# A change to a kernel

A Trainium2 kernel in Tile for eight cores. Each change is traced through the code before it is run; then its result is given, and at the end why.

## The inputs

From the reference program:

~~~python
D_MODEL = 1024
BATCH = 1
SEQ = 512
DEPTH = 1
HEAD_DIM = 64
N_Q_HEADS = D_MODEL // HEAD_DIM
N_KV_HEADS = N_Q_HEADS // 4
D_CONV = D_MODEL
CONV_WIDTH = 3
WINDOW = 128
BLOCK = 128
D_FF = ((8 * D_MODEL // 3 + 127) // 128) * 128
EPS = 1e-6
SPLITS = [D_CONV, D_CONV, D_CONV,
          N_Q_HEADS * HEAD_DIM, N_KV_HEADS * HEAD_DIM, N_KV_HEADS * HEAD_DIM,
          D_MODEL, D_MODEL]
D_IN = sum(SPLITS)
kernel_name = "hybrid_gated_conv_swa_encoder_block"
_drawn_inputs = setup_float32
def setup_float32(seed: int = 0) -> dict:
    key = jax.random.key(0)
    ks = jax.random.split(key, 16)
    nrm = jax.random.normal
    f32 = jnp.float32
    L, D = DEPTH, D_MODEL
    return {
        "x": nrm(ks[0], (BATCH, SEQ, D), f32),
        "c": nrm(ks[1], (BATCH, D), f32),
        "w_ada": nrm(ks[2], (L, D, 6 * D), f32) * (0.5 * D ** -0.5),
        "b_ada": nrm(ks[3], (L, 6 * D), f32) * 0.01,
        "norm1_gain": 1.0 + 0.02 * nrm(ks[4], (L, D), f32),
        "w_in": nrm(ks[5], (L, D, D_IN), f32) * D ** -0.5,
        "conv_w": nrm(ks[6], (L, CONV_WIDTH, D_CONV), f32) * CONV_WIDTH ** -0.5,
        "q_gain": 1.0 + 0.02 * nrm(ks[7], (L, HEAD_DIM), f32),
        "k_gain": 1.0 + 0.02 * nrm(ks[8], (L, HEAD_DIM), f32),
        "sink": 0.5 * nrm(ks[9], (L, N_Q_HEADS), f32),
        "w_o": nrm(ks[10], (L, D, D), f32) * D ** -0.5,
        "norm2_gain": 1.0 + 0.02 * nrm(ks[11], (L, D), f32),
        "w_up": nrm(ks[12], (L, D, 2 * D_FF), f32) * D ** -0.5,
        "ffn_conv_w": nrm(ks[13], (L, CONV_WIDTH, D_FF), f32) * CONV_WIDTH ** -0.5,
        "ffn_conv_b": 0.01 * nrm(ks[14], (L, D_FF), f32),
        "w_down": nrm(ks[15], (L, D_FF, D), f32) * D_FF ** -0.5,
    }
def setup_float32(seed=0):
    import zlib
    import numpy as np
    out = dict(_drawn_inputs(seed))
    spreads = {}
    factors = {'b_ada': 4.606,
     'norm1_gain': 7.692,
     'q_gain': 200.0,
     'k_gain': 200.0,
     'sink': 8.0,
     'norm2_gain': 64.0,
     'ffn_conv_b': 200.0}
    for name, (base, spread) in spreads.items():
        noise = np.random.default_rng([zlib.crc32(name.encode()), seed]).standard_normal(out[name].shape)
        drawn = base * np.exp(spread * noise) if base else spread * noise
        out[name] = __import__('jax').numpy.asarray(drawn.astype(out[name].dtype))
    for name, factor in factors.items():
        out[name] = (out[name] * factor).astype(out[name].dtype)
    return out
def setup_inputs():
    return {k: jnp.asarray(v).astype(jnp.bfloat16) for k, v in setup_float32(0).items()}
~~~

## The kernel

This version passes the check below.

~~~python
import numpy as np
import ml_dtypes
from concourse import mybir
import concourse.bass as bass
from concourse.libnrt import PhysicalAddress
from concourse.replica_groups import logical_to_physical_core_id
from concourse.kernels.custom_comms.operand import get_peer_info
ALL = ("core_a", "core_b", "hbm")
def input_shard_spec():
    return {
        "x": (None, ALL, None),
        "c": (None, ALL),
        "w_ada": (None, ALL, None),
        "conv_w": (None, None, ALL),
        "sink": (None, ALL),
        "ffn_conv_w": (None, None, ALL),
        "ffn_conv_b": (None, ALL),
    }
def kernel(tc, ins, outs):
    nc = tc.nc
    bf = mybir.dt.bfloat16
    f32 = mybir.dt.float32
    A = mybir.AluOpType
    F = mybir.ActivationFunctionType
    EPS = 1e-6
    G8 = [list(range(8))]
    x, w_ada, w_in = ins["x"][0], ins["w_ada"][0], ins["w_in"][0]
    w_o, w_up, w_down = ins["w_o"][0], ins["w_up"][0], ins["w_down"][0]
    out = outs[0][0]
    q = np.arange(128)[:, None]
    j = np.arange(384)[None, :]
    dist = np.abs(q + 128 - j)
    nd = np.where(dist <= 128, -dist.astype(np.float32), np.float32(-1e32))
    sel = np.zeros((128, 128), np.float32)
    sel[0:64, 0:64] = sel[0:64, 64:128] = np.eye(64)
    cst_d = nc.inline_tensor(np.concatenate([np.eye(128, dtype=np.float32), sel, nd], 1)[:, 128:].astype(ml_dtypes.bfloat16), name="cst")
    slopes = (2.0 ** (-8.0 * np.arange(1, 17) / 16)).astype(np.float32).reshape(8, 2)
    half = np.repeat([[1.0, 0.0], [0.0, 1.0]], 4, axis=0).astype(np.float32)
    sl_d = nc.inline_tensor(np.concatenate([slopes, half], 1), name="slopes")
    def after(inst, dep):
        tc.add_manual_dep(inst.ins, dep.ins.name,
                          mybir.DependencyInfo(mybir.DependencyClass.Sync, mybir.DependencyReason.DATA),
                          reason="keep the DMA queues free for the exchange")
    with tc.sbuf_pool(name="sb", bufs=1) as P, tc.psum_pool(name="ps", bufs=1) as PS, \
            tc.sbuf_pool(name="wk", bufs=2) as W:
        def bank(tag, shape=(128, 512), dt=f32):
            return PS.tile(list(shape), dt, name=tag, tag=tag, bufs={"mm": 3, "sc": 2, "pT": 1, "oT": 1, "sm": 1}[tag])
        xg = [P.tile([128, 8, 128], bf, name=f"xg{i}") for i in range(4)]
        mod1 = P.tile([128, 8, 16], f32, name="mod1")
        mod2 = P.tile([128, 8, 32], f32, name="mod2")
        zr = P.tile([128, 8, 128], bf, name="zr")
        hp = [P.tile([128, 8, 128], bf, name=f"hp{i}") for i in range(4)]
        sqr = P.tile([128, 8, 128], bf, name="sqr")
        actr = [P.tile([128, 8, 128], bf, name=f"actr{i}") for i in range(3)]
        fing = [P.tile([128, 8, 256], bf, name=f"fing{i}") for i in range(2)]
        xo = P.tile([128, 512], bf, name="xo")
        bufs = xg + [xo, mod1, mod2, zr, sqr] + hp + actr + fing
        with tc.collective(replica_groups=G8, sems=18, shared_outs=[b[:] for b in bufs]) as cc, \
                tc.manual_schedule():
            sem = iter(cc.sems)
            def send(dst, src, how, pattern):
                s = next(sem)
                inc = cc.remote_dma_broadcast_einops(dst[:], src, remote_sem=s, **{how: pattern})
                trig = cc.last_trigger
                cc.wait_inc(s, inc, acquire=[dst[:]])
                return trig
            def peer(arm, rank):
                phys = logical_to_physical_core_id(arm.logical - arm.logical % 8 + rank, arm.node_id_4)
                return PhysicalAddress.from_phys(phys, node_id=arm.node_id_4)
            def send_to_0(dst, src):
                s = next(sem)
                for arm in tc.SwitchCoreId([mybir.EngineType.Pool], n=128):
                    rank = arm.logical % 8
                    to = get_peer_info(arm.pa, peer(arm, 0))
                    cc.remote_dma(dst[:, rank, :], src, remote_sem=s, pid=to.peer_pid, routing_id=to.peer_routing_id,
                                  dma_engine_mask=to.peer_dma_mask)
                    if rank == 0:
                        inc = sum(get_peer_info(peer(arm, r), arm.pa).peer_dma_mask.bit_count() for r in range(8))
                        cc.wait_inc(s, inc, acquire=[dst[:]])
            def send_residual():
                s = next(sem)
                for arm in tc.SwitchCoreId([mybir.EngineType.Pool], n=128):
                    rank = arm.logical % 8
                    p0 = (rank % 2) * 64
                    for d in range(2):
                        to = get_peer_info(arm.pa, peer(arm, d * 4 + rank // 2))
                        cc.remote_dma(xo[p0:p0 + 64, :], xs[:, d * 512:d * 512 + 512], remote_sem=s, pid=to.peer_pid,
                                      routing_id=to.peer_routing_id, dma_engine_mask=to.peer_dma_mask)
                    g = rank % 4
                    inc = sum(get_peer_info(peer(arm, r), arm.pa).peer_dma_mask.bit_count() for r in (2 * g, 2 * g + 1))
                    cc.wait_inc(s, inc, acquire=[xo[:]])
            ld = nc.sync.dma_start
            gd = nc.gpsimd.dma_start
            cT = P.tile([128, 1], bf, name="cT")
            prN = P.tile([24, 128], bf, name="prN")
            prQ = P.tile([8, 128], bf, name="prQ")
            prB = P.tile([64, 128], bf, name="prB")
            cst = P.tile([128, 512], bf, name="cst_sb")
            sel2, negd = cst[0:64, 0:128], cst[:, 128:512]
            ident = P.tile([128, 128], bf, name="ident")
            wada1 = P.tile([128, 2048], bf, name="wada1")
            xs = P.tile([64, 1024], bf, name="xs")
            SEC = {"q": 3072, "cc": 1024, "cu": 2048, "cb": 0, "ga": 4608, "gb": 5632}
            win = {}
            wkv = P.tile([128, 8, 2, 64], bf, name="w_kv")
            def load_win(nm):
                win[nm] = P.tile([128, 8, 128], bf, name="w_" + nm)
                return ld(out=win[nm][:], in_=w_in[:, bass.ds(pid * 128 + SEC[nm], 128)].rearrange("(k p) c -> p k c", p=128))
            sd = nc.scalar.dma_start
            sd(out=wada1[:, 0:1024], in_=w_ada[:, 0:1024])
            nc.scalar.preload_act_table_set("natural_log_exp_and_others")
            ld(out=xs[:], in_=x)
            ld(out=cT[:], in_=ins["c"].rearrange("o p -> p o"))
            sd(out=wada1[:, 1024:2048], in_=w_ada[:, 1024:2048])
            nc.vector.memset(prB[:], 0.0)
            nc.vector.memset(ident[:], 0.0)
            gd(out=prN[8:24, :], in_=ins["b_ada"][0, 0:2048].rearrange("(k p) -> k p", p=128))
            gd(out=prN[0:8, :], in_=ins["norm1_gain"][0].rearrange("(k p) -> k p", p=128))
            nc.gpsimd.affine_select(out=ident[:], in_=ident[:], pattern=[[-1, 128]], compare_op=A.not_equal, fill=1.0, base=0, channel_multiplier=1)
            pid = nc.sync.partition_id()
            win["q"] = P.tile([128, 8, 128], bf, name="w_q")
            def load_q(i):
                return ld(out=win["q"][:, 4 * i:4 * i + 4, :], in_=w_in[i * 512:(i + 1) * 512, bass.ds(pid * 128 + SEC["q"], 128)].rearrange("(k p) c -> p k c", p=128))
            load_q(0)
            kvo = (pid // 2) * 64
            def load_kv(i):
                for r in range(2):
                    d = ld(out=wkv[:, 4 * i:4 * i + 4, r, :], in_=w_in[i * 512:(i + 1) * 512, bass.ds(kvo + 4096 + 256 * r, 64)].rearrange("(k p) c -> p k c", p=128))
                return d
            load_kv(0)
            sinkb = P.tile([128, 2], bf, name="sinkb")
            slp = P.tile([128, 4], f32, name="slp")
            for i, nm in enumerate(("q_gain", "k_gain")):
                gd(out=prQ[i:i + 1, :].rearrange("p (h c) -> p h c", h=2), in_=ins[nm][0:1, :].unsqueeze(1).to_broadcast([1, 2, 64]))
            gd(out=prQ[2:5, :], in_=ins["conv_w"][0])
            gd(out=sinkb[:], in_=ins["sink"][0:1, :].to_broadcast([128, 2]))
            eps = P.tile([128, 1], f32, name="eps")
            nc.vector.memset(eps[:], EPS)
            ones = P.tile([128, 512], bf, name="ones")
            nc.vector.memset(ones[:], 1.0)
            oblk = P.tile([128, 128], bf, name="oblk")
            nc.vector.memset(oblk[:], 0.0)
            nc.vector.memset(oblk[0:64, 0:64], 1.0)
            nc.vector.memset(oblk[64:128, 64:128], 1.0)
            wps = bank("sm")
            for _ in range(7):
                nc.tensor.matmul(wps[:], lhsT=ones[:, 0:128], rhs=ones[:], start=True, stop=True)
            def warm(k, tag="sm"):
                wps = bank(tag)
                for _ in range(k):
                    nc.tensor.matmul(wps[:], lhsT=ones[:, 0:128], rhs=ones[:], start=True, stop=True)
            def matvec(wt, n, bada, name, tag="sc"):
                ps = bank(tag)
                for jj in range(n):
                    nc.tensor.matmul(ps[:, jj:jj + 1], lhsT=wt[:, jj * 128:(jj + 1) * 128], rhs=cact[:], start=True, stop=True)
                ms = P.tile([128, n], f32, name=name)
                return ms, nc.vector.scalar_tensor_tensor(ms[:], bada, 0.125, ps[:, 0:n], op0=A.mult, op1=A.add)
            ce = P.tile([128, 1], f32, name="ce")
            cact = P.tile([128, 1], bf, name="cact")
            sqs = P.tile([64, 1024], bf, name="sqs")
            ss = P.tile([64, 3], f32, name="ss")
            nc.scalar.activation(sqs[:, 0:512], xs[:, 0:512], F.Square, accum_out=ss[:, 0:1])
            nc.vector.tensor_tensor_reduce(sqs[:, 512:1024], xs[:, 512:1024], xs[:, 512:1024], 1.0 / 1024, EPS, A.mult, A.add, ss[:, 1:2])
            nc.scalar.activation(ss[:, 2:3], ss[:, 0:1], F.Ln, scale=1.0 / 1024, bias=ss[:, 1:2])
            nc.scalar.activation(ce[:], cT[:], F.Exp, scale=-1.0)
            nc.vector.tensor_scalar(ce[:], ce[:], 1.0, None, op0=A.add)
            nc.vector.reciprocal(ce[:], ce[:])
            nc.scalar.activation(ss[:, 2:3], ss[:, 2:3], F.Exp, scale=-0.5)
            dgx = P.tile([64, 64], bf, name="dgx")
            nc.vector.tensor_scalar(dgx[:], ident[0:64, 0:64], ss[:, 2:3], None, op0=A.mult)
            nc.vector.tensor_tensor(cact[:], ce[:], cT[:], op=A.mult)
            xl = P.tile([128, 4, 128], bf, name="xl")
            for i in range(4):
                tp = bank(("mm", "mm", "mm", "oT")[i], (128, 2, 64))
                for k in range(2):
                    nc.tensor.matmul(tp[:, k, :], lhsT=xs[:, (2 * i + k) * 128:(2 * i + k + 1) * 128], rhs=dgx[:], start=True, stop=True)
                if i % 2 == 0:
                    nc.vector.tensor_copy(xl[:, i, :], tp[:].rearrange("p k t -> p (k t)"))
                else:
                    xl_op = nc.scalar.copy(xl[:, i, :], tp[:].rearrange("p k t -> p (k t)"))
            pn = bank("sc", (128, 32), bf)
            nc.tensor.transpose(pn[:, 0:24], prN[:], ident[0:24, 0:24])
            prNT = P.tile([128, 24], f32, name="prNT")
            nc.vector.tensor_copy(prNT[:], pn[:, 0:24])
            ms1, ms1_op = matvec(wada1, 16, prNT[:, 8:24], "ms1")
            ms1_op = nc.vector.scalar_tensor_tensor(ms1[:, 8:16], ms1[:, 8:16], 0.125, prNT[:, 0:8], op0=A.add, op1=A.mult)
            send(xg[0], xl[:, 0, :], "repeat", "R p f -> S p R f")
            send(mod1, ms1[:], "repeat", "R p f -> S p R f")
            for i in range(1, 4):
                send(xg[i], xl[:, i, :], "repeat", "R p f -> S p R f")
            for jj in range(3):
                n = 128 if jj < 2 else 96
                sd(out=prB[12 + 3 * jj:15 + 3 * jj, 0:n], in_=ins["ffn_conv_w"][0, :, 128 * jj:128 * jj + n])
            sd(out=prB[21:23, :], in_=ins["ffn_conv_b"][0, 0:256].rearrange("(k p) -> k p", p=128))
            sd(out=prB[23:24, 0:96], in_=ins["ffn_conv_b"][0:1, 256:352])
            send_residual()
            warm(8)
            m1 = P.tile([128, 16], f32, name="m1")
            nc.vector.tensor_reduce(m1[:], mod1[:].rearrange("p r j -> p j r"), axis=mybir.AxisListType.X, op=A.add)
            hT = P.tile([128, 8, 512], bf, name="hT")
            for k in range(8):
                o = hT[:, k, :].rearrange("p (r t) -> p r t", r=8)
                i_ = xg[k // 2][:, :, (k % 2) * 64:(k % 2) * 64 + 64]
                if k % 2 == 1:
                    nc.scalar.activation(o, i_, F.Identity, scale=m1[:, 8 + k:9 + k], bias=m1[:, k:k + 1])
                else:
                    nc.vector.tensor_scalar(o, i_, m1[:, 8 + k:9 + k], m1[:, k:k + 1], op0=A.mult, op1=A.add)
            after(load_kv(1), xl_op)
            after(load_q(1), ms1_op)
            ld(out=slp[:], in_=sl_d[bass.ds(pid, 1), :].to_broadcast([128, 4]))
            ld(out=prB[0:8, :], in_=ins["norm2_gain"][0].rearrange("(k p) -> k p", p=128))
            ld(out=prB[32:64, :], in_=ins["b_ada"][0, 2048:6144].rearrange("(k p) -> k p", p=128))
            ld(out=cst[:], in_=cst_d[:, :])
            load_win("gb")
            for nm in ("cc", "cu", "ga", "cb"):
                load_win(nm)
            chunks = []
            def ldq(out, in_, gate_op=None):
                d = ld(out=out, in_=in_)
                if len(chunks) > 2:
                    after(d, chunks[-3])
                if gate_op is not None:
                    after(d, gate_op)
                chunks.append(d)
            wada2 = P.tile([128, 4096], bf, name="wada2")
            for i in range(2):
                ldq(wada2[:, i * 2048:(i + 1) * 2048], w_ada[:, 2048 + i * 2048:4096 + i * 2048])
            half_c = (pid // 4) * 512
            wo = P.tile([128, 8, 512], bf, name="wo")
            for i in range(2):
                ldq(wo[:, 4 * i:4 * i + 4, :], w_o[i * 512:(i + 1) * 512, bass.ds(half_c, 512)].rearrange("(k p) c -> p k c", p=128))
            wua = P.tile([128, 8, 352], bf, name="wua")
            wug = P.tile([128, 8, 352], bf, name="wug")
            for wt, o in ((wua, 0), (wug, 2816)):
                for i in range(2):
                    ldq(wt[:, 4 * i:4 * i + 4, :], w_up[i * 512:(i + 1) * 512, bass.ds(pid * 352 + o, 352)].rearrange("(k p) c -> p k c", p=128))
            wd = [P.tile([128, 8, 512], bf, name=f"wd{i}") for i in range(3)]
            wdv = w_down.rearrange("(r f) c -> f r c", r=8)
            def load_wd(i, gate_op=None):
                jj, r = i // 4, 2 * (i % 4)
                n = 128 if jj < 2 else 96
                ldq(wd[jj][:n, r:r + 2, :], wdv[jj * 128:jj * 128 + n, r:r + 2, bass.ds(half_c, 512)], gate_op)
            for i in range(3):
                load_wd(i)
            def proj_mm(ps, lhs, ks=range(8)):
                for k in ks:
                    nc.tensor.matmul(ps[:], lhsT=lhs(k), rhs=hT[:, k, :], start=(k == 0), stop=(k == 7))
            def wl(nm):
                return lambda k: win[nm][:, k, :]
            qps = bank("mm")
            kps = bank("mm")
            kvl = lambda k: wkv[:, k, :, :]
            for i in range(2):
                proj_mm(qps, wl("q"), range(2 * i, 2 * i + 2))
                proj_mm(kps, kvl, range(2 * i, 2 * i + 2))
            proj_mm(kps, kvl, range(4, 8))
            ppq = bank("pT", (128, 32), bf)
            nc.tensor.transpose(ppq[:, 0:5], prQ[0:5, :], ident[0:5, 0:5])
            kvs = P.tile([128, 512], bf, name="kvs")
            nc.vector.tensor_copy(kvs[:], kps[:])
            sqk = W.tile([128, 512], bf, name="sqt")
            nc.vector.tensor_tensor(sqk[0:64, :], kvs[0:64, :], kvs[0:64, :], op=A.mult)
            prQT = P.tile([128, 5], f32, name="prQT")
            nc.vector.tensor_copy(prQT[:], ppq[:, 0:5])
            cwf = prQT[:, 2:5]
            nsink = P.tile([128, 2], f32, name="nsink")
            nc.vector.tensor_scalar(nsink[:], sinkb[:], -1.0, None, op0=A.mult)
            qkg = P.tile([128, 1], f32, name="qkg")
            nc.vector.scalar_tensor_tensor(qkg[:], prQT[:, 0:1], 0.125, prQT[:, 1:2], op0=A.mult, op1=A.mult)
            bias = P.tile([128, 2, 384], f32, name="bias")
            for h in range(2):
                nc.vector.tensor_scalar(bias[:, h, :], negd, slp[:, h:h + 1], None, op0=A.mult)
            sbs = {}
            for n in range(3):
                w = 384 if n else 256
                sbs[n] = P.tile([128, 2, 385], f32, name=f"sbs{n}")
                nc.gpsimd.tensor_copy(sbs[n][:, :, w], nsink[:])
            sbs[3] = sbs[0]
            proj_mm(qps, wl("q"), range(4, 8))
            sqq = W.tile([128, 512], bf, name="sqt")
            nc.scalar.activation(sqq[:], qps[:], F.Square)
            kss = bank("sc")
            nc.tensor.matmul(kss[:], lhsT=ones[0:64, 0:128], rhs=sqk[0:64, :], start=True, stop=True)
            kd = bank("sc")
            nc.tensor.matmul(kd[:], lhsT=sel2, rhs=kvs[0:64, :], start=True, stop=True)
            vps = bank("pT", (128, 4, 64), bf)
            for t in range(4):
                nc.tensor.transpose(vps[:, t, :], kvs[64:128, t * 128:(t + 1) * 128], ident[64:128, 64:128])
            gbp = bank("mm")
            proj_mm(gbp, wl("gb"), range(0, 3))
            def rstd(pss):
                r = W.tile([128, 512], f32, name="rqk")
                nc.scalar.activation(r[:], pss[:], F.Ln, scale=1.0 / 64, bias=eps[:])
                nc.scalar.activation(r[:], r[:], F.Exp, scale=-0.5)
                return r
            rk = rstd(kss)
            vt = P.tile([128, 4, 64], bf, name="vt")
            nc.vector.tensor_copy(vt[:], vps[:])
            kn = P.tile([128, 512], bf, name="kn")
            nc.vector.tensor_tensor(kn[:], kd[:], rk[:], op=A.mult)
            qss = bank("sc")
            nc.tensor.matmul(qss[:], lhsT=oblk[:], rhs=sqq[:], start=True, stop=True)
            proj_mm(gbp, wl("gb"), range(3, 8))
            rq = rstd(qss)
            nc.scalar.preload_act_table(F.Tanh)
            qn = P.tile([128, 512], bf, name="qn")
            nc.vector.scalar_tensor_tensor(qn[:], qps[:], qkg[:], rq[:], op0=A.mult, op1=A.mult)
            st = {}
            def scores(n):
                k0, k1 = max(0, n - 1), min(3, n + 1)
                nk = k1 - k0 + 1
                w = nk * 128
                off = (k0 - (n - 1)) * 128
                m = W.tile([128, 2], f32, name="m")
                den = W.tile([128, 2], f32, name="den")
                p = W.tile([128, 2, 386], bf, name="p")
                for h in range(2):
                    sc = bank("sc")
                    nc.tensor.matmul(sc[:, 0:w], lhsT=qn[64 * h:64 * h + 64, n * 128:(n + 1) * 128],
                                     rhs=kn[64 * h:64 * h + 64, k0 * 128:k0 * 128 + w], start=True, stop=True)
                    nc.vector.tensor_tensor_reduce(sbs[n][:, h, 0:w], sc[:, 0:w], bias[:, h, off:off + w], -1.0,
                                                   nsink[:, h:h + 1], A.add, A.min, m[:, h:h + 1])
                st[n] = (k0, nk, p, den, m)
            def exps(n):
                k0, nk, p, den, m = st[n]
                w = nk * 128
                for h in range(2):
                    nc.scalar.activation(p[:, h, 0:w + 1], sbs[n][:, h, 0:w + 1], F.Exp, scale=-1.0, bias=m[:, h:h + 1], accum_out=den[:, h:h + 1])
            def pscale(n):
                k0, nk, p, den, m = st[n]
                nc.vector.reciprocal(den[:], den[:])
                for h in range(2):
                    nc.vector.tensor_scalar(p[:, h, 0:nk * 128], p[:, h, 0:nk * 128], den[:, h:h + 1], None, op0=A.mult)
            def ptrans(n):
                k0, nk, p, den, m = st[n]
                pT = bank("pT", (128, 2, 3, 128), bf)
                pTs = W.tile([128, 2, 3, 128], bf, name="pTs")
                for h in range(2):
                    for kb in range(nk):
                        nc.tensor.transpose(pT[:, h, kb, :], p[:, h, kb * 128:(kb + 1) * 128], ident[:])
                st[n] = (k0, nk, pTs, pT)
            def pcopy(n):
                k0, nk, pTs, pT = st[n]
                nc.scalar.copy(pTs[:, :, 0:nk, :], pT[:, :, 0:nk, :])
            z = P.tile([128, 2, 512], bf, name="z")
            z1 = P.tile([128, 512], f32, name="z1")
            z2 = P.tile([128, 512], f32, name="z2")
            tb = P.tile([128, 512], f32, name="tb")
            def pv(n):
                k0, nk, pTs, _ = st[n]
                oT = bank("oT", (128, 128))
                for h in range(2):
                    for kb in range(nk):
                        nc.tensor.matmul(oT[64 * h:64 * h + 64, :], lhsT=vt[:, k0 + kb, :],
                                         rhs=pTs[:, h, kb, :], start=(kb == 0), stop=(kb == nk - 1))
                st[n] = oT
            def gate(n):
                sl = slice(n * 128, (n + 1) * 128)
                nc.vector.scalar_tensor_tensor(z2[:, sl], tb[:, sl], 1.0, st[n][:], op0=A.add, op1=A.mult)
            nc.scalar.activation(tb[:], gbp[:], F.Tanh, scale=0.5)
            ccp, cup, gap, cbp = bank("mm"), None, None, None
            proj_mm(ccp, wl("cc"), range(0, 2))
            ppb = bank("sm", (128, 64), bf)
            nc.tensor.transpose(ppb[:], prB[:], ident[0:64, 0:64])
            scores(0)
            exps(0)
            prBT = P.tile([128, 64], f32, name="prBT")
            nc.vector.tensor_copy(prBT[:], ppb[:])
            g2n = P.tile([128, 4], f32, name="g2n")
            nc.vector.tensor_scalar(g2n[:], prBT[:, 0:4], slp[:, 2:3], None, op0=A.mult)
            nc.vector.scalar_tensor_tensor(g2n[:], prBT[:, 4:8], slp[:, 3:4], g2n[:], op0=A.mult, op1=A.add)
            fcw = lambda n, tap, jj: prBT[0:n, 12 + 3 * jj + tap:13 + 3 * jj + tap]
            fcb = lambda n, jj: prBT[0:n, 21 + jj:22 + jj]
            proj_mm(ccp, wl("cc"), range(2, 6))
            scores(1)
            exps(1)
            proj_mm(ccp, wl("cc"), range(6, 8))
            pscale(0)
            cup = bank("mm")
            proj_mm(cup, wl("cu"), range(0, 3))
            scores(2)
            ptrans(0)
            pcopy(0)
            exps(2)
            ccs = P.tile([128, 512], f32, name="ccs")
            nc.scalar.copy(ccs[:], ccp[:])
            proj_mm(cup, wl("cu"), range(3, 6))
            pscale(1)
            pv(0)
            scores(3)
            proj_mm(cup, wl("cu"), range(6, 8))
            ptrans(1)
            pcopy(1)
            exps(3)
            gate(0)
            pscale(2)
            ms2, _ = matvec(wada2, 32, prBT[:, 32:64], "ms2", "sm")
            t_m2 = send(mod2, ms2[:], "repeat", "R p f -> S p R f")
            gap = bank("mm")
            proj_mm(gap, wl("ga"), range(0, 3))
            pv(1)
            ptrans(2)
            u = P.tile([128, 512], f32, name="u")
            nc.vector.tensor_tensor(u[:], cup[:], ccs[:], op=A.mult)
            cv = P.tile([128, 512], f32, name="cv")
            nc.scalar.activation(cv[:], u[:], F.Copy, scale=cwf[:, 1:2])
            pcopy(2)
            gate(1)
            pscale(3)
            xop = bank("sm", (128, 4, 128), bf)
            for k in range(4):
                nc.tensor.transpose(xop[:, k, :], xo[:, k * 128:(k + 1) * 128], ident[:])
            proj_mm(gap, wl("ga"), range(3, 8))
            pv(2)
            ptrans(3)
            nc.vector.scalar_tensor_tensor(cv[:, 1:512], u[:, 0:511], cwf[:, 0:1], cv[:, 1:512], op0=A.mult, op1=A.add)
            nc.vector.scalar_tensor_tensor(cv[:, 0:511], u[:, 1:512], cwf[:, 2:3], cv[:, 0:511], op0=A.mult, op1=A.add)
            gate(2)
            ta = P.tile([128, 512], f32, name="ta")
            nc.scalar.activation(ta[:], gap[:], F.Tanh, scale=0.5)
            pcopy(3)
            xoT = P.tile([128, 4, 128], f32, name="xoT", tag="w_q")
            nc.scalar.copy(xoT[:], xop[:])
            wv_ = P.tile([128, 512], f32, name="wv_", tag="ccs")
            nc.vector.scalar_tensor_tensor(wv_[:], ta[:], 1.0, cv[:], op0=A.add, op1=A.mult)
            m2t = P.tile([128, 32], f32, name="m2t")
            nc.vector.tensor_reduce(m2t[:], mod2[:].rearrange("p r j -> p j r"), axis=mybir.AxisListType.X, op=A.add)
            m2 = m2t[:]
            sh2 = P.tile([128, 8], bf, name="sh2")
            nc.vector.tensor_copy(sh2[:], m2[:, 8:16])
            cbs = []
            zsl = (slice(0, 256), slice(256, 416), slice(416, 512))
            for i in range(3):
                cbp = bank("mm", (128, zsl[i].stop - zsl[i].start))
                for k in range(8):
                    nc.tensor.matmul(cbp[:], lhsT=win["cb"][:, k, :], rhs=hT[:, k, zsl[i]], start=(k == 0), stop=(k == 7))
                    if i == 0 and k == 5:
                        pv(3)
                        gate(3)
                cbs.append(cbp)
            NB = [128, 128, 96]
            shp = bank("sm")
            for gi, wt in ((0, wua), (1, wug)):
                for jj in range(3):
                    n = NB[jj]
                    for k in range(8):
                        nc.tensor.matmul(shp[0:n, gi * 3 + jj:gi * 3 + jj + 1], lhsT=wt[:, k, jj * 128:jj * 128 + n], rhs=sh2[:, k:k + 1],
                                         start=(k == 0), stop=(k == 7))
            warm(5, "sc")
            for i in range(3):
                sl = zsl[i]
                nc.vector.tensor_tensor(z1[:, sl], cbs[i][:], wv_[:, sl], op=A.mult)
                nc.vector.tensor_tensor(z[:, 0, sl], z1[:, sl], z2[:, sl], op=A.add)
                if i < 2:
                    nc.scalar.copy(z[:, 1, sl], z[:, 0, sl])
                else:
                    nc.vector.tensor_copy(z[:, 1, sl], z[:, 0, sl])
            t_z = send(zr, z[:].rearrange("p d (g t) -> p (d g) t", g=4), "rearrange", "R p S t -> S p R t")
            nc.scalar.preload_act_table_set("natural_log_exp_and_others")
            m2h = m2.rearrange("p (s h b) -> p s h b", s=4, h=2)
            mo = P.tile([128, 4, 4], f32, name="mo")
            nc.vector.tensor_scalar(mo[:], m2h[:, :, 0, :], slp[:, 2:3], None, op0=A.mult)
            nc.vector.scalar_tensor_tensor(mo[:], m2h[:, :, 1, :], slp[:, 3:4], mo[:], op0=A.mult, op1=A.add)
            g1h = P.tile([128, 4], f32, name="g1h")
            nc.vector.tensor_scalar(g1h[:], mo[:, 0, :], 0.5, None, op0=A.mult)
            a2 = P.tile([128, 4], f32, name="a2")
            nc.vector.scalar_tensor_tensor(a2[:], mo[:, 2, :], 1.0, g2n[:], op0=A.add, op1=A.mult)
            g1a = P.tile([128, 4], f32, name="g1a")
            nc.vector.tensor_tensor(g1a[:], g1h[:], a2[:], op=A.mult)
            xoa = P.tile([128, 4, 128], f32, name="xoa", tag="w_kv")
            nc.gpsimd.tensor_tensor(xoa[:], xoT[:], a2[:].unsqueeze(2).to_broadcast([128, 4, 128]), op=A.mult)
            x1 = P.tile([128, 4, 128], f32, name="x1", tag="w_gb")
            sq1 = P.tile([128, 4, 128], f32, name="sq1")
            sqb = P.tile([128, 128], bf, name="sqb")
            yps = []
            for b in range(4):
                yp = bank(("mm", "mm", "mm", "pT")[b], (128, 128))
                for r in range(8):
                    nc.tensor.matmul(yp[:], lhsT=wo[:, r, b * 128:(b + 1) * 128], rhs=zr[:, r, :], start=(r == 0), stop=(r == 7))
                hs = P.tile([128, 128], bf, name=f"hs{b}")
                nc.vector.scalar_tensor_tensor(hs[:], yp[:], g1a[:, b:b + 1], xoa[:, b, :], op0=A.mult, op1=A.add)
                send(hp[b], hs[:], "repeat", "R p t -> S p R t")
                nc.vector.scalar_tensor_tensor(x1[:, b, :], yp[:], g1h[:, b:b + 1], xoT[:, b, :], op0=A.mult, op1=A.add)
                nc.scalar.activation(sq1[:, b, :], x1[:, b, :], F.Square)
                if b > 1:
                    nc.vector.tensor_tensor(sq1[:, 0, :], sq1[:, 0, :], sq1[:, b - 1, :], op=A.add)
            nc.vector.tensor_tensor(sqb[:], sq1[:, 0, :], sq1[:, 3, :], op=A.add)
            t_sq = send(sqr, sqb[:], "repeat", "R p t -> S p R t")
            for i in range(3, 12):
                load_wd(i, t_sq)
            shb = P.tile([128, 6], f32, name="shb")
            for c0, c1, n in ((0, 2, 128), (2, 3, 96), (3, 5, 128), (5, 6, 96)):
                nc.vector.tensor_copy(shb[0:n, c0:c1], shp[0:n, c0:c1])
            bt = P.tile([128, 3], f32, name="bt")
            am = [P.tile([128, 514], f32 if jj else bf, name=f"am{jj}", ) for jj in range(3)]
            dg = P.tile([128, 3, 128], bf, name="dg")
            for tap in range(3):
                nc.gpsimd.tensor_scalar(dg[:, tap, :], ident[:], fcw(128, tap, 0), None, op0=A.mult)
            for jj in range(3):
                n = NB[jj]
                nc.vector.tensor_tensor(bt[0:n, jj:jj + 1], fcw(n, 0, jj), fcw(n, 1, jj), op=A.add)
                nc.vector.tensor_tensor(bt[0:n, jj:jj + 1], bt[0:n, jj:jj + 1], fcw(n, 2, jj), op=A.add)
                nc.vector.tensor_tensor(bt[0:n, jj:jj + 1], bt[0:n, jj:jj + 1], shb[0:n, jj:jj + 1], op=A.mult)
                nc.vector.tensor_tensor(bt[0:n, jj:jj + 1], bt[0:n, jj:jj + 1], fcb(n, jj), op=A.add)
                nc.vector.tensor_scalar(am[jj][0:n, 0:1], shb[0:n, jj:jj + 1], -1.0, None, op0=A.mult)
                nc.vector.tensor_scalar(am[jj][0:n, 513:514], shb[0:n, jj:jj + 1], -1.0, None, op0=A.mult)
            NB = [128, 128, 96]
            KS = (0, 4, 1, 5, 2, 6, 3, 7)
            def up_mm(ps, wt, jj, ks):
                n = NB[jj]
                for k in ks:
                    nc.tensor.matmul(ps[0:n, :], lhsT=wt[:, k, jj * 128:jj * 128 + n], rhs=hp[k % 4][:, 4 * (k // 4):4 * (k // 4) + 4, :],
                                     start=(k == KS[0]), stop=(k == KS[-1]))
            r2f = P.tile([128, 512], f32, name="r2f")
            r2b = P.tile([128, 512], bf, name="r2b")
            hps = P.tile([128, 8, 512], bf, name="hps")
            def scale(k, eng):
                eng.tensor_tensor(hps[:, k, :], hp[k % 4][:, 4 * (k // 4):4 * (k // 4) + 4, :].rearrange("p g t -> p (g t)"), r2b[:], op=A.mult)
            def gate_mm(ps, jj, ks):
                n = NB[jj]
                for k in ks:
                    nc.tensor.matmul(ps[0:n, :], lhsT=wug[:, k, jj * 128:jj * 128 + n], rhs=hps[:, k, :],
                                     start=(k == KS[0]), stop=(k == KS[-1]))
            gl, at = {}, {}
            def a_mul(ps, jj):
                n = NB[jj]
                nc.vector.tensor_tensor(am[jj][0:n, 1:513], ps[0:n, :], r2f[0:n, :], op=A.mult)
            ats, t2s = {}, {}
            def a_tap(jj, dve=False):
                n = NB[jj]
                ats[jj] = P.tile([128, 512], f32, name=f"at{jj}", tag=("z1", "z2", "ta")[jj])
                nc.scalar.activation(ats[jj][0:n, :], am[jj][0:n, 1:513], F.Identity, scale=fcw(n, 1, jj), bias=bt[0:n, jj:jj + 1])
                if dve:
                    return
                t2s[jj] = P.tile([128, 512], f32, name=f"t2{jj}", tag=("w_cc", "w_cu", "w_ga")[jj])
                nc.scalar.activation(t2s[jj][0:n, :], am[jj][0:n, 2:514], F.Copy, scale=fcw(n, 2, jj))
                nc.gpsimd.tensor_tensor(ats[jj][0:n, :], ats[jj][0:n, :], t2s[jj][0:n, :], op=A.add)
            def a_tap2(jj):
                n = NB[jj]
                nc.vector.scalar_tensor_tensor(ats[jj][0:n, :], am[jj][0:n, 2:514], fcw(n, 2, jj), ats[jj][0:n, :], op0=A.mult, op1=A.add)
            def a_gelu(jj):
                n = NB[jj]
                nc.vector.scalar_tensor_tensor(ats[jj][0:n, :], am[jj][0:n, 0:512], fcw(n, 0, jj), ats[jj][0:n, :], op0=A.mult, op1=A.add)
                gl[jj] = P.tile([128, 512], f32, name=f"gl{jj}", tag=("u", "cv", "tb")[jj])
                nc.scalar.activation(gl[jj][0:n, :], ats[jj][0:n, :], F.Gelu_apprx_tanh)
            act = [P.tile([128, 2, 512], bf, name=f"act{i}") for i in range(3)]
            nc.gpsimd.memset(act[2][96:128, :, :], 0.0)
            def g_post(ps, jj):
                n = NB[jj]
                nc.vector.scalar_tensor_tensor(act[jj][0:n, 0, :], ps[0:n, :], shb[0:n, 3 + jj:4 + jj], gl[jj][0:n, :], op0=A.add, op1=A.mult)
                nc.vector.tensor_copy(act[jj][0:n, 1, :], act[jj][0:n, 0, :])
                return send(actr[jj], act[jj][:].rearrange("p d (g t) -> p (d g) t", g=4), "rearrange", "R p S t -> S p R t")
            ap = [bank("mm") for _ in range(3)]
            for i in range(4):
                for jj in range(3):
                    up_mm(ap[jj], wua, jj, KS[2 * i:2 * i + 2])
                if i == 1:
                    ssp = bank("oT")
                    for d in range(2):
                        nc.tensor.matmul(ssp[:], lhsT=ones[:, 0:128], rhs=sqr[:, 4 * d:4 * d + 4, :], start=(d == 0), stop=(d == 1))
                    nc.scalar.activation(r2f[:], ssp[:], F.Ln, scale=1.0 / 1024, bias=eps[:])
                    nc.scalar.activation(r2b[:], r2f[:], F.Exp, scale=-0.5)
                    nc.scalar.activation(r2f[:], r2f[:], F.Exp, scale=-0.5)
                    nc.scalar.preload_act_table(F.Gelu_apprx_tanh)
            g0, g1 = bank("sc"), bank("sc")
            for k in (3, 7):
                scale(k, nc.gpsimd)
            for k in (0, 4, 1, 5):
                scale(k, nc.vector)
            a_mul(ap[0], 0)
            for k in (2, 6):
                scale(k, nc.vector)
            gate_mm(g0, 0, KS[0:5])
            a_mul(ap[1], 1)
            a_tap(1, True)
            a_mul(ap[2], 2)
            a_tap2(1)
            cps = bank("oT")
            for tap in range(3):
                nc.tensor.matmul(cps[:], lhsT=dg[:, tap, :], rhs=am[0][:, tap:tap + 512], start=(tap == 0), stop=(tap == 2))
            gl[0] = P.tile([128, 512], f32, name="gl0", tag="u")
            nc.scalar.activation(gl[0][:], cps[:], F.Gelu_apprx_tanh, bias=bt[:, 0:1])
            gate_mm(g0, 0, KS[5:8])
            gate_mm(g1, 1, KS)
            a_tap(2)
            g_post(g0, 0)
            a_gelu(1)
            a_gelu(2)
            g_post(g1, 1)
            g2p = bank("mm")
            gate_mm(g2p, 2, KS)
            g_post(g2p, 2)
            x2 = P.tile([128, 4, 128], bf, name="x2")
            dps = [bank(tag, (128, 128)) for tag in ("mm", "mm", "oT", "sm")]
            def down(jj, b):
                n = NB[jj]
                for r in range(8):
                    nc.tensor.matmul(dps[b][:], lhsT=wd[jj][0:n, r, b * 128:(b + 1) * 128], rhs=actr[jj][0:n, r, :],
                                     start=(jj == 0 and r == 0), stop=(jj == 2 and r == 7))
                if jj == 2:
                    nc.vector.scalar_tensor_tensor(x2[:, b, :], dps[b][:], mo[:, 3, b:b + 1], x1[:, b, :], op0=A.mult, op1=A.add)
            def finish(i):
                fp = bank("pT", (128, 2, 128), bf)
                for b in range(2):
                    nc.tensor.transpose(fp[:, b, :], x2[:, 2 * i + b, :], ident[:])
                fin = P.tile([128, 256], bf, name=f"fin{i}")
                op = nc.vector.tensor_copy(fin[:], fp[:].rearrange("p i c -> p (i c)"))
                send_to_0(fing[i], fin[:])
                return op
            for b in range(4):
                down(0, b)
            for b in range(2):
                down(1, b)
            for b in range(2):
                down(2, b)
            down(1, 2)
            finish(0)
            down(1, 3)
            down(2, 2)
            down(2, 3)
            finish(1)
            for arm in tc.SwitchCoreId([mybir.EngineType.SP], n=128):
                if arm.logical % 8 == 0:
                    for i in range(2):
                        for d in range(2):
                            c0 = d * 512 + i * 256
                            ld(out=out[:, c0:c0 + 256].rearrange("(g t) c -> t g c", g=4), in_=fing[i][:, 4 * d:4 * d + 4, :])
~~~

## The check

Each version is built for the chip and then run in the instruction-level simulator with its race detector on. The run must end, and the outputs must be finite and agree with the reference within bounds. A version can fail by a data race, a semaphore race, a deadlock, NaN or inf, wrong values, a read of memory that it has not written, or a refusal by the build. The simulator fills memory that was never written with NaN and refuses most reads of bytes that still belong to an earlier tile. Tile gives a tile its slot at its first write; tiles of one tag take their slots in the order in which the code first writes them, while other ready work may be reordered; a deadlock over slots is found when the kernel is built. The race detector takes semaphore waits and drains, with what follows from them, as order. Queue order serves between TensorE's matmuls and transposes, except in the row-tile case below; on another engine it does not order a compute instruction's write after an earlier compute instruction's read, whatever the distance. It also counts as data races, when nothing orders them, two engines on one PSUM bank and 32-partition quadrant, reads included; two matmuls from different row tiles of one tiling mode into one bank and quadrant; and two Pool instructions in which different Q7 cores both read or both write the same 16 partitions, the cores being counted from each operand's start partition. A wait on an engine's compute instruction covers its earlier compute instructions. Most reads of SBUF or PSUM bytes last written under another tensor's name are refused, padding included.

## Change 1, to the kernel above

~~~diff
--- before.py
+++ after.py
@@ -188,11 +188,6 @@
             send(mod1, ms1[:], "repeat", "R p f -> S p R f")
             for i in range(1, 4):
                 send(xg[i], xl[:, i, :], "repeat", "R p f -> S p R f")
-            for jj in range(3):
-                n = 128 if jj < 2 else 96
-                sd(out=prB[12 + 3 * jj:15 + 3 * jj, 0:n], in_=ins["ffn_conv_w"][0, :, 128 * jj:128 * jj + n])
-            sd(out=prB[21:23, :], in_=ins["ffn_conv_b"][0, 0:256].rearrange("(k p) -> k p", p=128))
-            sd(out=prB[23:24, 0:96], in_=ins["ffn_conv_b"][0:1, 256:352])
             send_residual()
             warm(8)
             m1 = P.tile([128, 16], f32, name="m1")
@@ -212,6 +207,10 @@
             ld(out=prB[32:64, :], in_=ins["b_ada"][0, 2048:6144].rearrange("(k p) -> k p", p=128))
             ld(out=cst[:], in_=cst_d[:, :])
             load_win("gb")
+            ld(out=prB[12:18, :].rearrange("(t j) c -> t j c", t=3), in_=ins["ffn_conv_w"][0, :, 0:256].rearrange("t (j c) -> t j c", j=2))
+            ld(out=prB[18:21, 0:96], in_=ins["ffn_conv_w"][0, :, 256:352])
+            ld(out=prB[21:23, :], in_=ins["ffn_conv_b"][0, 0:256].rearrange("(k p) -> k p", p=128))
+            ld(out=prB[23:24, 0:96], in_=ins["ffn_conv_b"][0:1, 256:352])
             for nm in ("cc", "cu", "ga", "cb"):
                 load_win(nm)
             chunks = []
@@ -369,7 +368,9 @@
             g2n = P.tile([128, 4], f32, name="g2n")
             nc.vector.tensor_scalar(g2n[:], prBT[:, 0:4], slp[:, 2:3], None, op0=A.mult)
             nc.vector.scalar_tensor_tensor(g2n[:], prBT[:, 4:8], slp[:, 3:4], g2n[:], op0=A.mult, op1=A.add)
-            fcw = lambda n, tap, jj: prBT[0:n, 12 + 3 * jj + tap:13 + 3 * jj + tap]
+            def fcw(n, tap, jj):
+                row = 12 + 2 * tap + jj if jj < 2 else 18 + tap
+                return prBT[0:n, row:row + 1]
             fcb = lambda n, jj: prBT[0:n, 21 + jj:22 + jj]
             proj_mm(ccp, wl("cc"), range(2, 6))
             scores(1)
~~~

### Trace

1. The diff, hunk by hunk.
 - Hunk 1 drops five `sd(...)` loads on the Activation queue: three of `ffn_conv_w` into `prB[12 + 3 * jj:15 + 3 * jj, 0:n]`, and two of `ffn_conv_b` into rows 21 to 23.
 - Hunk 2 adds four `ld(...)` loads on the SP queue after `load_win("gb")`. They write rows 12:18 through a rearranged view, rows 18:21 in columns 0:96, rows 21:23, and row 23 in columns 0:96.
 - Hunk 3 turns `fcw` from a lambda into a function with the row map `12 + 2 * tap + jj` for jj < 2 and `18 + tap` for jj = 2.
 - No pool tag, PSUM bank or exchange semaphore changes.

2. Hunk 1: does a wait go with the removed block? The loads carried no `after(...)` and nothing used their return values. `send_residual()` follows and reads `xs`, not `prB`. The only reader of `prB` is `nc.tensor.transpose(ppb[:], prB[:], ident[0:64, 0:64])`, far below both positions. Tile derives its wait from whichever writes are recorded, so no wait is orphaned.

3. Hunk 2, order on SP. Ahead of the new loads stand `after(load_kv(1), xl_op)`, `after(load_q(1), ms1_op)`, the `slp`, `prB[0:8]`, `prB[32:64]` and `cst` loads, and `load_win("gb")`. `xl_op` is a ScalarE copy and `ms1_op` a VectorE op, both earlier in the text, and neither needs the new rows. The first need for them is the `ppb` transpose. No SP instruction ahead of the new loads waits on that transpose, so no cycle forms. `chunks` is filled only by `ldq`, so its three-deep gating is unchanged.

4. Initial contents. `nc.vector.memset(prB[:], 0.0)` writes all 64 rows and 128 columns before any load. Columns 96:128 of rows 18:21 and of row 23 therefore hold zero, and rows 8:12 and 24:32 are zero too. The memset precedes the DMAs in the text on the same tile, so Tile orders it, as it must for `prB[0:8]`. Rows never loaded cannot bring NaN into the transpose.

5. Hunk 3, row map, assuming the loads land where their names say. View row (t, j) of `prB[12:18]` is partition 12 + 2t + j. The first, t=0 j=0, is 12; a middle one, t=1 j=1, is 15; the last, t=2 j=1, is 17. `fcw` gives tap 0, jj 0: 12; tap 1, jj 1: 15; tap 2, jj 1: 17. For jj = 2, tap 0 is 18 and tap 2 is 20, matching rows 18:21. `fcb` reads 21 + jj, which gives 21, 22 and 23. Every user (`dg`, `bt`, `a_tap`, `a_tap2`, `a_gelu`) goes through `fcw`, so no old index survives. The map agrees with the intent.

6. Source side. A core's shard of `ffn_conv_w` is 2816 / 8 = 352 wide. `[0, :, 0:256]` viewed as `t (j c) -> t j c` has steps 352, 128, 1 and counts 3, 2, 128. The last dim is contiguous. The 96-column load covers 256:352, exactly the shard's end. DRAM has no partitions, so this view is legal.

7. Destination side. `prB[12:18, :].rearrange("(t j) c -> t j c", t=3)` has dim 0 t with a step of two rows and count 3, then j with a step of one row and count 2, then 128 elements. Does a later dim then step whole partitions? It does: j steps 128 elements, exactly one row of `prB`.

8. The Trainium skill's DMA page warns of just this form. The DGE takes the partition from dim 0 alone and applies later steps inside that partition's row, so such a copy builds, runs and puts data in unrelated bytes. The exemption is a destination walked through a shape register; here the shapes are constants and no register appears on the destination.

9. By that rule: at t=0, j=0 lands in partition 12, bytes 0 to 255 of `prB`'s row, and j=1 lands in partition 12 at bytes 256 to 511, past the row. At t=1 the partition is 14, and at t=2 it is 16. Partitions 13, 15 and 17 keep their zeros. The overrun falls on whatever tile follows `prB`.

10. Which tile is that? The printed lines do not fix the address; `ident` is one candidate. `ident` would then hold tap weights in rows 12, 14 and 16, and the `ppb` transpose reads `ident[0:64, 0:64]`. The check refuses most reads of bytes last written under another tensor's name. If another tile is hit, its reader meets the same refusal, or the overrun is reported as out of bounds.

11. Can merging dims rescue the destination? Alone, (t, j) folds to six rows of step one, because two rows times three is contiguous. The source does not fold the same way: t steps 352, not 256. If the builder folds (t, j) on the destination, it becomes `[row, 6]` by 128 and all is well. Whether it does is not in the printed lines. Flat addressing in the simulator would also hide the fault.

12. If nothing refuses the stray read, the second tap block (rows 13, 15, 17) is zero or misplaced. `fcw(n, tap, 1)` for taps 0 and 2 reads rows 13 and 17, both zero, and the middle tap reads 15, also zero. Channel block 1 would then have no convolution, which gives wrong values.

13. The other new loads are plain: rows 18:21, 21:23 and 23:24 step partitions in dim 0 only. The rearranged `ffn_conv_b` view is on the DRAM side, which closes them.

14. Weighing. Order, initial contents and the row map hold. The one serious place is the rows 12:18 load, whose j dim steps partitions. Under the skill's rule it runs past `prB`'s row into another tile, certain on every schedule. The likely first report is an access outside the tile, or a read of bytes written under another name, ahead of wrong taps. A pass remains possible if the destination is folded or addressed flat.

Verdict before the run: it reads memory that it has not written, or goes out of bounds (chance of passing: 39 in 100).

### Result

The version read memory that it had not written, or went out of bounds.

~~~text
concourse.bass_interp.WorkerFailure: Worker process crashed during simulation: 1 (exit code 1), 2 (exit code 1), 3 (exit code 1), 4 (exit code 1), 5 (exit code 1), 6 (exit code 1), 7 (exit code 1), 8 (exit code 1)
Worker 1 raised ValueError: prB_129: access pattern [[256, 3], [1, 256]] at element offset 1536, with 2-byte elements, spans bytes [0, 512) of each partition, counted from the tensor's first byte there, but the tensor's bytes there are [0, 256). On trn2 a run past the end does not wrap into the next partition: it lands on whatever is allocated after the tensor in the same one. Keep the access inside the tensor, or allocate one tensor that covers the whole range
(The other workers' errors are in this exception's `raised`, and on stderr.)
~~~

## Trying a fix

Step 9 found this fault: offset 1536 is partition 12 times 128 elements, `[256, 3]` is the two-row t step, and `[1, 256]` is j folded with c, 512 bytes against `prB`'s 256. One load per tap puts j in dim 0 and keeps `fcw`.

~~~diff
--- before.py
+++ after.py
@@ -208,5 +208,6 @@
             ld(out=cst[:], in_=cst_d[:, :])
             load_win("gb")
-            ld(out=prB[12:18, :].rearrange("(t j) c -> t j c", t=3), in_=ins["ffn_conv_w"][0, :, 0:256].rearrange("t (j c) -> t j c", j=2))
+            for t in range(3):
+                ld(out=prB[12 + 2 * t:14 + 2 * t, :], in_=ins["ffn_conv_w"][0, t, 0:256].rearrange("(j c) -> j c", c=128))
             ld(out=prB[18:21, 0:96], in_=ins["ffn_conv_w"][0, :, 256:352])
             ld(out=prB[21:23, :], in_=ins["ffn_conv_b"][0, 0:256].rearrange("(k p) -> k p", p=128))
~~~

Each load writes two whole rows, 256 bytes per partition, with partitions only in dim 0, so nothing passes the end of `prB`. Tap t, block j lands in row 12 + 2t + j, which `fcw` reads, and the source has the form of the passing `ffn_conv_b` load. The new risk is two more DMAs on SP ahead of the later weight loads. They depend on nothing later, and no tile or exchange semaphore is added, so a second hidden fault seems unlikely. Chance of passing: 92 in 100.

The patched version passed the check.

The run confirms that rows 12 to 17 can be loaded tap by tap with `fcw` unchanged, and no second fault showed; the patched version was not run on a chip. The patch cures the fault and adds no order by hand. It keeps the move to SP and the new row order but gives up the saving in loads: six loads stand there instead of four, against five on the Activation queue before the change.

## Why change 1 failed

The rule that decides the case is in the Trainium skill's DMA page: an SBUF-side pattern takes its partition from dim 0 alone, and every later step stays inside that partition. No shape register exempts this load. Before the change, one DMA for each jj wrote `prB[12 + 3 * jj:15 + 3 * jj, 0:n]`, which steps partitions only in dim 0.

A chip would be harmed as well: by the same page such a load builds, runs and puts the data in unrelated bytes. Which tile would be overwritten is not printed, and this was not run.

The trace in hindsight. Steps 7 to 9 decided it, and they hold.

Step 11 left open whether the builder would fold (t, j) into six rows. The message settles that it did not, and shows j joined with c instead. The doubt about flat addressing is settled too, since the run past the row was refused.

Step 10's neighbour `ident` was a guess, and remains unprinted. The wrong taps of step 12 were not seen, as the check stopped first. The patched version avoids them, since each tap's load fills its own two rows through dim 0, and its pass bears out the row map of step 5.

To carry over. When several row loads are merged into one DMA through a rearranged view, check on the SBUF side that only dim 0 steps partitions, unless the side is a destination walked through a shape register; otherwise a later dim that steps a whole row runs on inside the same partition, past the tensor's end.
